# A change to a kernel

A Trainium2 kernel in Tile. Each change is traced through the code before it is run; then its result is given, and at the end why.

## The inputs

From the reference program:

~~~python
D_MODEL = 1024
BATCH = 1
SEQ = 2048
DEPTH = 1
GRID_W = 64
CTX_LEN = 256
N_HEADS_A = 8
HEAD_DIM_A = 128
WIDTH_A = N_HEADS_A * HEAD_DIM_A
QKV_CONV = 3
CHUNK = 64
WIDTH_B = 1024
N_GROUPS_B = 8
CONV_B = 3
N_DIR = 2
SPLIT_SIZES = (3 * WIDTH_A, WIDTH_A, 2 * N_DIR * N_HEADS_A, WIDTH_B, WIDTH_B, WIDTH_B, WIDTH_B, D_MODEL, D_MODEL)
IN_COLS = sum(SPLIT_SIZES)
DN_ALPHA = (2.0 * DEPTH) ** 0.25
DN_BETA = (8.0 * DEPTH) ** -0.25
LN_EPS = 1e-5
RMS_EPS = 1e-6
L2_EPS = 1e-6
kernel_name = "hybrid_gdn_shortconv_dit_block"
_first_inputs = setup_inputs
_drawn_inputs = setup_inputs
def setup_inputs(seed: int = 0) -> dict:
    key = jax.random.key(seed)
    ks = jax.random.split(key, 20)
    f32 = jnp.float32
    nrm = lambda k, shape, s: jax.random.normal(k, shape, f32) * s
    dt = jnp.exp(jax.random.uniform(ks[9], (DEPTH, N_DIR, N_HEADS_A), f32, np.log(1e-3), np.log(1e-1)))
    return {
        "x": nrm(ks[0], (BATCH, SEQ, D_MODEL), 1.0),
        "c": nrm(ks[1], (BATCH, D_MODEL), 1.0),
        "ctx": nrm(ks[2], (BATCH, CTX_LEN, D_MODEL), 1.0),
        "c_ctx": nrm(ks[3], (D_MODEL,), 1.0),
        "w_mod": nrm(ks[4], (DEPTH, D_MODEL, 3 * D_MODEL), 0.5 * D_MODEL ** -0.5),
        "b_mod": nrm(ks[5], (DEPTH, 3 * D_MODEL), 0.01),
        "w_in": nrm(ks[6], (DEPTH, D_MODEL, IN_COLS), D_MODEL ** -0.5),
        "b_in": nrm(ks[7], (DEPTH, IN_COLS), 0.01),
        "conv_qkv_w": nrm(ks[8], (DEPTH, QKV_CONV, 3 * WIDTH_A), QKV_CONV ** -0.5),
        "a_log": jnp.log(jax.random.uniform(ks[10], (DEPTH, N_DIR, N_HEADS_A), f32, 1.0, 16.0)),
        "dt_bias": dt + jnp.log(-jnp.expm1(-dt)),
        "o_norm_w": 1.0 + nrm(ks[11], (DEPTH, HEAD_DIM_A), 0.01),
        "conv_b_w": nrm(ks[12], (DEPTH, CONV_B, WIDTH_B), CONV_B ** -0.5),
        "conv_b_b": nrm(ks[13], (DEPTH, WIDTH_B), 0.01),
        "w_a": nrm(ks[14], (DEPTH, WIDTH_A, D_MODEL), DN_BETA * WIDTH_A ** -0.5),
        "w_b": nrm(ks[15], (DEPTH, WIDTH_B, D_MODEL), DN_BETA * WIDTH_B ** -0.5),
        "w_out": nrm(ks[16], (DEPTH, D_MODEL, D_MODEL), DN_BETA * D_MODEL ** -0.5),
        "ln_g": 1.0 + nrm(ks[17], (DEPTH, D_MODEL), 0.01),
        "ln_b": nrm(ks[18], (DEPTH, D_MODEL), 0.01),
    }
def setup_inputs(seed=0):
    import zlib
    import numpy as np
    out = dict(_first_inputs(seed))
    spreads = {}
    factors = {'ctx': 8.0,
     'c_ctx': 8.0,
     'b_mod': 8.0,
     'b_in': 8.0,
     'a_log': 8.0,
     'dt_bias': 5.424,
     'o_norm_w': 8.0,
     'conv_b_b': 8.0,
     'ln_g': 5.75,
     'ln_b': 5.802}
    for name, (base, spread) in spreads.items():
        noise = np.random.default_rng([zlib.crc32(name.encode()), seed]).standard_normal(out[name].shape)
        drawn = base * np.exp(spread * noise) if base else spread * noise
        out[name] = __import__('jax').numpy.asarray(drawn.astype(out[name].dtype))
    for name, factor in factors.items():
        out[name] = (out[name] * factor).astype(out[name].dtype)
    return out
def setup_inputs(seed=0):
    import zlib
    import numpy as np
    out = dict(_drawn_inputs(seed))
    spreads = {}
    factors = {'o_norm_w': 200.0,
     'conv_b_b': 200.0,
     'ln_g': 170.495,
     'ln_b': 180.538,
     'conv_b_w': 14.899,
     'w_b': 3.656}
    for name, (base, spread) in spreads.items():
        noise = np.random.default_rng([zlib.crc32(name.encode()), seed]).standard_normal(out[name].shape)
        drawn = base * np.exp(spread * noise) if base else spread * noise
        out[name] = __import__('jax').numpy.asarray(drawn.astype(out[name].dtype))
    for name, factor in factors.items():
        out[name] = (out[name] * factor).astype(out[name].dtype)
    return out
~~~

## The kernel

This version passes the check below. Parts that the changes do not touch are left out, as marked.

~~~python
from contextlib import ExitStack, contextmanager
import concourse.bass as bass
import concourse.tile as tile
from concourse import mybir
from concourse.masks import make_identity
F32 = mybir.dt.float32
FR = mybir.dt.float32r
AF = mybir.ActivationFunctionType
ALU = mybir.AluOpType
PSUM = bass.MemoryType.PSUM
DRAM = bass.MemoryType.DRAM
AXX = mybir.AxisListType.X
P = 128
D = 1024
KT = 8
H = 8
NX = 16
NCH = 18
L2_EPS = 1e-6
RMS_EPS = 1e-6
LN_EPS = 1e-5
DN_ALPHA = 2.0 ** 0.25
NEG = -1.0e30
FILL = lambda i: {-3: 24, -2: 84, -1: 56}[i] if i < 0 else 24 if i < 16 else 24 if i < 25 else 27
JOBS = [("b", t) for t in (1, 2, 0, 3)] + [("a", g) for g in range(4)]
ORDER, LATE = "1675243", "43"
GROUPS = [[6, 7, 8, 9], [4, 5, 10, 11], [2, 3, 12, 13], [0, 1, 14, 15]]
def bc(ap, n):
    return ap.to_broadcast([ap.shape[0], ap.shape[1], n])
class Kern:
    def __init__(self, tc):
        self.tc = tc
        self.nc = tc.nc
        self.es = ExitStack()
        self.due, self.tick, self.phase_of, self.pending, self.tail, self.yx = [], 0, {}, [], False, None
    def consts(self, pool, tmp):
        nc = self.nc
        ident = pool.tile([P, P], F32, name="ident")
        make_identity(nc, ident)
        self.ident = ident
        def blk(name, pat, sl, n, scale=None, **kw):
            t = pool.tile([P, n], F32, name=name)
            nc.vector.reduce_sum(t, sl(ident.rearrange(pat, **kw)), axis=mybir.AxisListType.XY if n == 1 else AXX)
            return t
        one = lambda name, b, lo, hi: blk(name, "p (a b) -> p a b", lambda v: v[:, :, lo:hi], 1, b=b)
# ... lines 46 to 65 stand in the diff
            mk = pool.tile([P, P], F32, name=f"mask{d}")
            nc.gpsimd.memset(mk, 0.0)
            nc.gpsimd.affine_select(out=mk, in_=mk, compare_op=ALU.is_ge, fill=NEG, base=0,
                                    pattern=[[st, P]], channel_multiplier=cm)
            self.mask.append(mk)
    def gdn_pools(self, es):
        tc = self.tc
        self.gb = self.pool(es, "gb", 2)
        self.g2 = es.enter_context(tc.tile_pool(name="g2", bufs=2, reuse_waits="tile"))
        self.g1 = es.enter_context(tc.tile_pool(name="g1", bufs=1, reuse_waits="tile"))
        self.pg = es.enter_context(tc.tile_pool(name="pg", bufs=2, space=PSUM, reuse_waits="tile"))
# ... lines 77 to 82 stand in the diff
        v["kT"] = self.gk.tile([P, H, P], F32, name="kT", bufs=3)
        nc.sync.dma_start(v["kT"], src["kT"])
        v["gcb"] = self.gb.tile([P, H, P], F32, name="gcb")
        nc.sync.dma_start(v["gcb"].rearrange("p h t -> p (h t)"), src["gc"])
    def visit_load_q(self, v):
        if v["latent"]:
            v["qT"] = self.g1.tile([P, H, P], F32, name="qT")
            self.nc.sync.dma_start(v["qT"], v["src"]["qT"])
    def visit_load2(self, v):
        nc, g2, d, ci = self.nc, self.g2, v["d"], v["n"]
        src = v["src"]
        v["kt"] = kt = g2.tile([P, H, P], F32, name="kt")
        nc.sync.dma_start(kt, src["k"])
        v["vh"] = g2.tile([P, H, P], F32, name="vh")
        nc.sync.dma_start(v["vh"], src["v"])
        nc.gpsimd.tensor_tensor(out=kt, in0=kt, in1=bc(v["kd8"].unsqueeze(2), P), op=ALU.mult)
    def visit_decay(self, v):
        nc, g2, d, ci = self.nc, self.g2, v["d"], v["n"]
        gcT = self.gc[:, ci, d * 8:d * 8 + 8]
        cj = self.cc[:, ci, d * 8:d * 8 + 8]
        gcb = v["gcb"]
        gl = gcb[:, :, 127 if d == 0 else 0]
        t8 = g2.tile([P, 8], F32, name="t8", bufs=4)
        nc.vector.scalar_tensor_tensor(out=t8, in0=gcT, scalar=-1.0, in1=gl, op0=ALU.mult, op1=ALU.add)
        nc.vector.tensor_scalar(out=t8, in0=t8, scalar1=0.0, scalar2=None, op0=ALU.min)
        v["kd8"] = kd8 = g2.tile([P, 8], F32, name="kd8", bufs=4)
        nc.scalar.activation(out=kd8, in_=t8, func=AF.Exp)
        nc.vector.tensor_tensor(out=kd8, in0=kd8, in1=cj, op=ALU.mult)
        v["d8"] = d8 = g2.tile([P, 8], F32, name="d8", bufs=4)
        nc.scalar.activation(out=d8, in_=gl, func=AF.Exp)
        if v["latent"]:
            v["qd"] = qd = g2.tile([P, H, P], F32, name="qd", bufs=3)
            nc.scalar.activation(out=qd, in_=gcb, func=AF.Exp)
            nc.gpsimd.tensor_tensor(out=qd, in0=qd, in1=v["qT"], op=ALU.mult)
        for h in range(H):
            nc.vector.scalar_tensor_tensor(out=gcb[:, h, :], in0=gcb[:, h, :], scalar=gcT[:, h:h + 1], in1=self.mask[d],
                                           op0=ALU.subtract, op1=ALU.min)
        nc.scalar.activation(out=gcb, in_=gcb, func=AF.Exp)
        v["cj"] = cj
    def gram(self, v, name, rhs):
        nc = self.nc
        v[name] = N = self.g2.tile([P, H, P], F32, name=name, bufs=2 if name == "N" else 3)
        kT, keep = v["kT"], v["keep"][name]
        if v["again"]:
            nc.sync.dma_start(N, keep)
            nc.vector.tensor_tensor(out=N, in0=N, in1=v["gcb"], op=ALU.mult)
            return
        for g in range(2):
            hs = slice(4 * g, 4 * g + 4)
            kk = self.pg.tile([P, 4, P], F32, name="gram")
            for h in range(4 * g, 4 * g + 4):
                nc.tensor.matmul(kk[:, h - 4 * g, :], kT[:, h, :], rhs[:, h, :], start=True, stop=True)
            if v["latent"]:
                kc = self.g1.tile([P, 4, P], F32, name="zat", bufs=2)
                co = self.cc[:, v["n"], 8 - 8 * v["d"]:16 - 8 * v["d"]]
                nc.scalar.copy(out=kc, in_=kk)
                nc.gpsimd.tensor_tensor(out=kc, in0=kc, in1=bc(co[:, hs].unsqueeze(2), P), op=ALU.mult)
                nc.sync.dma_start(keep[:, hs], kc)
# ... lines 141 to 172 stand in the diff
    def inv_w16(self, v):
        nc = self.nc
        wp = self.pi.tile([P, H, 32], F32, name="pinv")
# ... lines 176 to 185 stand in the diff
        dp = self.pi.tile([P, H, 32], F32, name="pinv")
        for h in range(H):
            for g in range(4):
                s = slice(32 * g, 32 * g + 32)
                nc.tensor.matmul(dp[s, h, :], v["w16"][s, h, :], r32[s, h, :], start=True, stop=True)
        cs = slice(16, 32) if d == 0 else slice(0, 16)
        nc.vector.scalar_tensor_tensor(out=r32[:, :, cs], in0=dp[:, :, cs], scalar=self.m16[d], in1=r32[:, :, cs],
                                       op0=ALU.mult, op1=ALU.add)
        nc.vector.transpose(self.fl(r32t), self.fl(r32))
        v["r64"] = r64 = g2.tile([P, H, 64], F32, name="r64")
        v["r64t"] = r64t = g2.tile([P, H, 64], F32, name="r64t", bufs=1)
        for hf in range(2):
            c = slice(32 * hf, 32 * hf + 32)
            nc.scalar.mul(out=r64[:, :, c], in_=r32, mul=self.m32[hf])
            nc.scalar.mul(out=r64t[:, :, c], in_=r32t, mul=self.m32[hf])
    def blocks(self, d, b):
        lo, hi = (0, 1) if d == 0 else (1, 0)
        return [(slice(2 * b * g + b * lo, 2 * b * g + b * lo + b), slice(2 * b * g + b * hi, 2 * b * g + b * hi + b))
                for g in range(P // (2 * b))]
    def inv_w32(self, v):
        nc = self.nc
        wp = self.pi.tile([P, H, 32], F32, name="pinv")
        v["w32"] = w32 = self.g2.tile([P, H, 32], F32, name="w32i", bufs=1)
        for p1, p2 in self.blocks(v["d"], 32):
            for h in range(H):
                nc.tensor.matmul(wp[p2, h, :], v["N"][p1, h, p2], v["r32t"][p1, h, :], start=True, stop=True)
        for _, p2 in self.blocks(v["d"], 32):
            with self.tc.high_priority(100):
                nc.scalar.copy(out=w32[p2], in_=wp[p2])
    def inv_d32(self, v):
        nc, d, r32, w32 = self.nc, v["d"], v["r32"], v["w32"]
        lo, hi = (0, 1) if d == 0 else (1, 0)
        dp = self.pi.tile([P, H, 32], F32, name="pinv")
        c1, c2 = slice(32 * lo, 32 * lo + 32), slice(32 * hi, 32 * hi + 32)
        blks = self.blocks(d, 32)
        for p1, p2 in blks:
            for h in range(H):
                nc.tensor.matmul(dp[p1, h, :], w32[p2, h, :], r32[p2, h, :], start=True, stop=True)
        for p1, _ in blks:
            nc.scalar.mul(out=v["r64"][p1, :, c2], in_=dp[p1], mul=-1.0)
        p1, p2 = blks[lo]
        dt = self.pi.tile([P, H, 32], F32, name="pinv")
        for h in range(H):
            nc.tensor.matmul(dt[p2, h, :], r32[p2, h, :], w32[p2, h, :], start=True, stop=True)
        nc.scalar.mul(out=v["r64t"][p2, :, c1], in_=dt[p2], mul=-1.0)
        v["R"] = R = self.g2.tile([P, H, P], F32, name="R")
        for hf in range(2):
            c = slice(64 * hf, 64 * hf + 64)
            nc.scalar.mul(out=R[:, :, c], in_=v["r64"], mul=self.m64[hf])
    def inv_w64(self, v):
        nc = self.nc
        (p1, p2), = self.blocks(v["d"], 64)
        wp = self.pi.tile([P, H, 64], F32, name="pinv")
        for h in range(H):
            nc.tensor.matmul(wp[p2, h, :], v["N"][p1, h, p2], v["r64t"][p1, h, :], start=True, stop=True)
        v["w64"] = self.g2.tile([P, H, 64], F32, name="w64", bufs=1)
        with self.tc.high_priority(100):
            nc.scalar.copy(out=v["w64"][p2], in_=wp[p2])
    def inv_d64(self, v):
# ... lines 245 to 249 left out
        nc.scalar.mul(out=v["R"][p1, :, p2], in_=dp[p1], mul=-1.0)
    def st_ks(self, v):
        if v["first"]:
# ... lines 253 to 262 left out
    def st_v(self, v, g):
        nc = self.nc
        ps = self.pst.tile([P, 4, P], F32, name="pst")
        for h in range(4 * g, 4 * g + 4):
            nc.tensor.matmul(ps[:, h - 4 * g, :], v["R"][:, h, :], v["vh"][:, h, :], start=True, stop=True)
        v["v2", g] = v2 = self.g2.tile([P, 4, P], F32, name="v2")
        with self.tc.high_priority(100):
            nc.scalar.copy(out=v2, in_=ps)
    def st_o(self, v, g):
        nc, S, v2 = self.nc, self.S[v["d"]], v["v2", g]
        if v["latent"]:
            po = self.pst.tile([P, 4, P], F32, name="pst")
            for h in range(4 * g, 4 * g + 4):
                j = h - 4 * g
                nc.tensor.matmul(po[:, j, :], v["qd"][:, h, :], S[:, h, :], start=True, stop=False)
                nc.tensor.matmul(po[:, j, :], v["QK"][:, h, :], v2[:, j, :], start=False, stop=True)
            v["o_cb"][0](g, po)
    def st_u(self, v, g):
        nc, S, v2 = self.nc, self.S[v["d"]], v["v2", g]
        pu = self.pst.tile([P, 4, P], F32, name="pst")
        for h in range(4 * g, 4 * g + 4):
            nc.tensor.matmul(pu[:, h - 4 * g, :], v["kt"][:, h, :], v2[:, h - 4 * g, :], start=True, stop=True)
        if v["first"]:
            nc.scalar.copy(out=S[:, 4 * g:4 * g + 4, :], in_=pu)
# ... lines 287 to 290 left out
    def load_w(self, src, c0, n=P):
        nc = self.nc
        raw = self.wp.tile([P, KT, n], F32, name="wraw", bufs=2)
        nc.sync.dma_start(raw, src[:, c0:c0 + n].rearrange("(k p) n -> p k n", p=P))
        return self.split_w(raw, n)
    def split_w(self, raw, n=P):
        wh = self.wp.tile([P, KT, n], FR, name="wh")
        wl = self.wp.tile([P, KT, n], FR, name="wl")
        self.split(wh, wl, raw, self.tail and self.nc.vector)
        return wh, wl
    def split(self, hi, lo, src, eng=None):
        self.nc.scalar.copy(out=hi, in_=src)
        (eng or self.nc.gpsimd).tensor_tensor(out=lo, in0=src, in1=hi.bitcast(F32), op=ALU.subtract)
    def dense(self, ps, w, a, msl=slice(None), nsl=slice(None)):
# ... lines 305 to 308 left out
            mm(ps, wh[:, k, msl], al[:, k, nsl], start=False, stop=False)
            mm(ps, wl[:, k, msl], ah[:, k, nsl], start=False, stop=(k == KT - 1))
    def build(self, I, out):
        tc, nc, es = self.tc, self.nc, self.es
        self.I = I
        x2 = I["x"][0]
        self.w_in = I["w_in"][0]
        cp = es.enter_context(tc.tile_pool(name="cp", bufs=1))
        dr = es.enter_context(tc.tile_pool(name="dr", bufs=1, space=DRAM))
        dt = lambda n, s: dr.tile(s, F32, name=n)
        lens = [512, 512, 512, 512, 256]
        self.t_d = [dt(f"td{i}", [7, P, 512]) for i in range(4)]
        self.qT_d = [dt(f"qTd{i}", [4, P, H, P]) for i in range(4)]
        self.kT_d = [dt(f"kTd{i}", [n // P, P, H, P]) for i, n in enumerate(lens)]
        self.k_d = [dt(f"kd{i}", [n // P, P, H, P]) for i, n in enumerate(lens)]
        self.v_d = [dt(f"vd{i}", [n // P, P, H, P]) for i, n in enumerate(lens)]
        self.yb_d = [dt(f"ybd{i}", [H, P, 512]) for i in range(4)]
        self.za_d = [dt(f"zad{i}", [4, P, H, P]) for i in range(4)]
        self.ga_d = [dt(f"gad{i}", [H, P, 512]) for i in range(4)]
        self.gb_d = [dt(f"gbd{i}", [H, P, 512]) for i in range(4)]
        self.mb_d = [dt(f"mbd{i}", [H, P, 512]) for i in range(4)]
        self.mg_d = [dt(f"mgd{i}", [H, P, 512]) for i in range(4)]
        self.ya_d = [dt(f"yad{i}", [H, P, 512]) for i in range(4)]
        self.o_d = [dt(f"od{i}", [P, H, P]) for i in range(NX)]
        self.kk_d = [dt(f"kkd{i}", [P, H, P]) for i in range(NX)]
        self.kq_d = [dt(f"kqd{i}", [P, H, P]) for i in range(NX)]
        self.gc_d = dt("gcd", [NCH, 16 * P])
        self.gate_d = dt("gated", [2, D])
        self.gc = cp.tile([P, NCH, 16], F32, name="gc")
        self.cc = cp.tile([P, NCH, 16], F32, name="cc")
        self.ngam = cp.tile([P, NCH, 16], F32, name="ngam")
        self.ssk = cp.tile([P, NCH, H], F32, name="ssk")
        self.ssq = cp.tile([P, NCH, H], F32, name="ssq")
        self.sqk = cp.tile([P, NCH, H], F32, name="sqk")
        self.eps_l2 = cp.tile([P, 1], F32, name="epsl2")
        nc.vector.memset(self.eps_l2, L2_EPS)
        nc.vector.memset(self.ssk, 0.0)
        self.eps_ln = cp.tile([P, 1], F32, name="epsln")
        nc.vector.memset(self.eps_ln, LN_EPS)
        e1, eb, ef, e2, ew = (ExitStack() for _ in range(5))
        self.projections(e1, eb, cp)
        eb.close()
        self.wp = self.pool(ew, "wp", 2, side="right")
        def settle():
            e1.close()
            self.pf = self.pool(ef, "pf", 2, space=PSUM)
            self.gdn_pools(e2)
        self.ek = ExitStack()
        fil = self.window(ew, settle)
        self.ek.close()
        e2.close()
        with ExitStack() as e3:
            self.final(e3, ew, x2, out[0], fil)
        ef.close()
        es.close()
    def pool(self, es, name, bufs=1, **kw):
        return es.enter_context(self.tc.tile_pool(name=name, bufs=bufs, reuse_waits="tile", **kw))
    def projections(self, es, eb, cp):
        nc, I = self.nc, self.I
# ... lines 368 to 376 left out
        with ExitStack() as em:
            ctx, xs = self.modulation(cp, self.pool(em, "wm", side="right"))
# ... lines 379 to 386 left out
        self.wp = self.pool(e1, "wp", 2, side="right")
# ... lines 388 to 395 left out
        for k in range(KT):
            self.turn_in(xs[0], k, 0, self.hb[0][k])
        for k in range(4):
            for kk in (k, k + 4):
                self.turn_in(xs[1], kk, 0, self.hb[1][kk])
# ... lines 401 to 407 left out
        steps = self.strassen(units)
# ... lines 409 to 411 left out
        raw = self.wp.tile([P, KT, P], F32, name="wraw")[:, :, 0:32]
# ... lines 413 to 421 left out
    def tokens_of(self, t):
        x = self.I["x"][0][t * 512:t * 512 + 512].rearrange("(b p) d -> b p d", p=P)
        at = None if t else [self.hb[1][2 * b:2 * b + 2] for b in range(4)]
        return [y for b in (0, 2) for y in self.tokens(self.st, [x[b], x[b + 1]], not t, at and at[b:b + 2])]
    def units(self, pair):
# ... lines 427 to 440 left out
        def add(c0, evac, bias=None):
            out.append(dict(c0=c0, evac=evac, bias=bias))
        def root():
            c = slice(8, 16) if pair else slice(0, NCH)
            nc.scalar.activation(out=self.sqk[:, c], in_=self.ssk[:, c], func=AF.Sqrt, bias=self.eps_l2)
        for kind, base in (("k", 8), ("v", 16), ("q", 0)):
            for h in range(0, H, 2):
                def evac(i, j, src, kind=kind, ct=base + h, h=h):
                    self.qkv_out(src, ct + i, kind, h + i, tts(j), 512)
                add((base + h) * P, evac)
# ... lines 451 to 458 left out
        def branch(m):
            xs, t = {}, {}
            col = lambda seg, i: bT[:, bcol(seg, m) + i:bcol(seg, m) + i + 1]
            c11 = lambda: ph["ev"].tile([P, 512], F32, name="c11")
            def evac_x(i, j, src):
                xs[i, j] = src
                if (i, j) == (0, 0):
                    xs[0, 0] = c11()
                    nc.scalar.activation(out=xs[0, 0], in_=src, func=AF.Identity, bias=col(0, 0))
            def evac_c(i, j, src):
                cx = src
                if (i, j) == (0, 0):
                    cx = xs[0, 0]
                    nc.vector.scalar_tensor_tensor(out=cx, in0=src, scalar=col(2, 0), in1=cx, op0=ALU.add, op1=ALU.mult)
                else:
                    nc.vector.tensor_tensor(out=cx, in0=src, in1=xs[i, j], op=ALU.mult)
# ... lines 475 to 496 left out
        first = len(out)
        for m in range(0, 8, 2):
            branch(m)
        out[first]["before"] = phase("b", open_b)
# ... lines 501 to 505 left out
        first = len(out)
# ... lines 507 to 520 left out
        out[first]["before"] = phase("g", open_g)
        if pair == 0:
            es = ExitStack()
            for q in range(4):
                def late(q=q):
                    if q == 0:
                        self.sp = self.pool(es, "sp")
                    xs = self.tokens(self.sp, [self.I["x"][0][r + q * P:r + q * P + P, :] for r in (1024, 1536)])
                    for k in range(4):
                        self.later(5 + k, lambda k=k: self.turn_pair(xs, q, k))
                out[first + 1 + 2 * q]["after"] = late
# ... lines 532 to 539 left out
    def prep_b(self, k):
        nc, hb = self.nc, self.hb
        b11, b12, b22, b21 = hb[0][k], hb[1][k], hb[1][k + 4], hb[0][k + 4]
        sub = lambda o, a, b: nc.vector.tensor_tensor(out=o, in0=a, in1=b, op=ALU.subtract)
        put = lambda c, src, eng=None: self.split(*self.B[c, k], src, eng)
# ... lines 545 to 555 left out
    def turn_pair(self, xs, q, k):
        nc = self.nc
        tp = self.pt.tile([P, 4, P], F32, name="pt")
        for i, (x, kk) in enumerate(((xs[0], k), (xs[1], k), (xs[1], k + 4), (xs[0], k + 4))):
            nc.tensor.transpose(tp[:, i, :], self.part(x, kk * P, P), self.ident)
# ... lines 561 to 563 left out
        for o, a, b in ((4, 1, 0), (1, 2, 1), (5, 2, 4), (6, 5, 3)):
            nc.vector.tensor_tensor(out=t[:, o], in0=t[:, a], in1=t[:, b], op=ALU.subtract)
# ... lines 566 to 581 left out
    def gate_rows(self, pool):
        nc, mm = self.nc, self.nc.tensor.matmul
        src = lambda i: self.I["w_mod"][0][i % KT * P:i % KT * P + P, 2048 + i // KT * 512:2560 + i // KT * 512]
        ps = last = None
        for i in range(17):
# ... lines 587 to 590 left out
            if last:
# ... lines 592 to 596 left out
                if k == KT - 1:
                    row = pool.tile([2, 512], F32, name="gw", bufs=2)
                    nc.scalar.copy(out=row, in_=ps)
# ... lines 600 to 604 left out
    def strassen(self, units):
# ... lines 606 to 608 left out
        def load(u):
            u["raw"] = []
            for kh in range(2):
                raw = ap.tile([P, 4, 256], F32, name=f"raw{kh}", bufs=2)
                nc.sync.dma_start(raw, self.w_in[512 * kh:512 * kh + 512, u["c0"]:u["c0"] + 256].rearrange("(k p) n -> p k n", p=P))
                u["raw"].append(raw)
        def sums(u, pool=nc.gpsimd):
# ... lines 616 to 618 left out
            for eng, o, a, b, op in ((pool, s1, a21, a22, ALU.add), (nc.vector, s2, s1, a11, ALU.subtract),
                                     (pool, s3, a11, a21, ALU.subtract), (nc.vector, s4, a12, s2, ALU.subtract)):
# ... lines 621 to 628 left out
        def product(u, c, ps, first, last):
            hi, lo = u["A"][c]
            for k in range(4):
                bh, bl = B[c, k]
                mm(ps, hi[:, k, :], bh, start=(first and k == 0), stop=False, skip_group_check=not first)
                mm(ps, hi[:, k, :], bl, start=False, stop=False, skip_group_check=not first)
                mm(ps, lo[:, k, :], bh, start=False, stop=(last and k == 3), skip_group_check=not first)
        def unit(u, nxt):
# ... lines 637 to 646 left out
            def combine(c, ps):
                if c == "1":
                    t["u2"] = tile("u2")
                    nc.scalar.copy(out=t["u2"], in_=ps)
# ... lines 651 to 661 left out
                elif c == "4":
                    stt(out=t["u3"], in0=t["u3"], scalar=b1, in1=ps, op0=ALU.add, op1=ALU.subtract)
# ... lines 664 to 667 left out
            for j, c in enumerate(ORDER):
# ... lines 669 to 682 left out
                else:
                    self.pending.append(post)
# ... lines 685 to 705 left out
        self.pending.append(units[-1]["close"])
    def later(self, n, fn):
        self.due.append((self.tick + n, fn))
# ... lines 709 to 714 left out
    def modulation(self, cp, wmp):
        nc, I = self.nc, self.I
        pt, pd, dma = self.pt, self.pd, nc.sync.dma_start
        cr = wmp.tile([16, P], F32, name="cr")
        dma(cr[0:8], I["c"][0].rearrange("(k p) -> k p", p=P))
        dma(cr[8:16], I["c_ctx"].rearrange("(k p) -> k p", p=P))
# ... lines 721 to 723 left out
        load = lambda k: dma(wm[k], I["w_mod"][0][k * P:(k + 1) * P, 0:2048])
        for k in range(6):
            load(k)
        rows = wmp.tile([P, 3, P], F32, name="rows")
        b_in = I["b_in"][0]
        nc.scalar.dma_start(rows[0:32, 0], b_in[0:4096].rearrange("(t p) -> t p", p=P))
        nc.scalar.dma_start(rows[32:80, 0], b_in[4128:10272].rearrange("(t p) -> t p", p=P))
        nc.scalar.dma_start(rows[0:72, 1], I["conv_qkv_w"][0].rearrange("w (t p) -> (w t) p", p=P))
        nc.scalar.dma_start(rows[72:96, 1], I["conv_b_w"][0].rearrange("w (t p) -> (w t) p", p=P))
        nc.scalar.dma_start(rows[96:104, 1], I["conv_b_b"][0].rearrange("(t p) -> t p", p=P))
        nc.scalar.dma_start(rows[104:105, 1], I["o_norm_w"])
        nc.scalar.dma_start(rows[0:24, 2], I["b_mod"][0].rearrange("(t p) -> t p", p=P))
        self.bab = cp.tile([32, 1], F32, name="bab")
        nc.scalar.dma_start(self.bab, b_in[4096:4128].unsqueeze(1))
# ... lines 738 to 740 left out
        ident = self.ident
        cst = pt.tile([P, 16], F32, name="pt")
        nc.tensor.transpose(cst, cr, ident[:16, :16])
# ... lines 744 to 752 left out
        nc.vector.tensor_tensor(out=cr4[:, :, 2:4], in0=ck, in1=cr4[:, :, 0:2].bitcast(F32), op=ALU.subtract)
        pr = [pd.tile([4, 512], F32, name="pd") for _ in range(4)]
        mm = nc.tensor.matmul
        sl = [slice(m * 512, (m + 1) * 512) for m in range(4)]
        for k in range(KT):
# ... lines 758 to 761 left out
            for m in range(4):
                if k in parts:
                    mm(pr[m], cr4[:, k, :], wh[:, sl[m]], start=False, stop=False)
                    mm(pr[m][0:2], cr4[:, k, 0:2], wl[:, sl[m]], start=False, stop=False)
                else:
                    mm(pr[m], cs4[:, k, :], wm[k][:, sl[m]], start=(k == 0), stop=(k == KT - 1))
# ... lines 768 to 770 left out
        for i, (n, t) in enumerate(((24, bmT), (80, self.biasT), (105, self.cvT))):
            i = (i + 2) % 3
            tp = pt.tile([P, n], F32, name="pt")
            nc.tensor.transpose(tp, rows[0:n, i], ident[:n, :n])
# ... lines 775 to 778 left out
        for m in range(4):
            if m % 2:
                nc.vector.tensor_copy(out=mrow[:, sl[m]], in_=pr[m])
            else:
                nc.scalar.copy(out=mrow[:, sl[m]], in_=pr[m])
        pmod = pt.tile([P, 16, 4], F32, name="pt")
        for m in range(16):
            nc.tensor.transpose(pmod[:, m, :], mrow[:, m * P:(m + 1) * P], ident[:4, :4])
        self.mods = mods = cp.tile([P, 16, 2], F32, name="mods")
        nc.vector.reduce_sum(mods, pmod.rearrange("p m (a s) -> p m s a", s=2), axis=AXX)
        nc.vector.tensor_tensor(out=mods, in0=mods, in1=bmT[:, 0:16].unsqueeze(2).to_broadcast([P, 16, 2]), op=ALU.add)
# ... lines 790 to 805 left out
    def tokens(self, pool, srcs, act=False, xs=None):
        nc, n = self.nc, len(srcs)
        xs = xs or [[pool.tile([P, D], F32, name="xt", bufs=None if pool is self.st else 2)] for _ in srcs]
        mv = pool.tile([P, n, 2], F32, name="lnmv", bufs=2)
        for b in range(n):
            w = D // len(xs[b])
            for i, x in enumerate(xs[b]):
                nc.sync.dma_start(x, srcs[b][:, i * w:i * w + w])
            st = pool.tile([P, 2, 6], F32, name="lnst", bufs=2)
            for i in range(2):
                nc.vector.bn_stats(st[:, i, :], self.part(xs[b], 512 * i, 512))
# ... lines 817 to 819 left out
        rs = self.rsqrt(pool, var)
        if act:
            nc.vector.scalar_tensor_tensor(out=var, in0=mv[:, :, 0], scalar=-1.0, in1=rs, op0=ALU.mult, op1=ALU.mult)
        for b in range(n):
            for x in xs[b]:
                if act:
                    nc.scalar.activation(out=x, in_=x, func=AF.Identity, scale=rs[:, b:b + 1], bias=var[:, b:b + 1])
                else:
                    nc.vector.tensor_scalar(out=x, in0=x, scalar1=mv[:, b, 0:1], scalar2=rs[:, b:b + 1],
                                            op0=ALU.subtract, op1=ALU.mult)
        return xs
# ... lines 831 to 842 left out
    def turn_in(self, xs, k, s, out):
        tp = (self.pd if s else self.pt).tile([P, len(xs), P], F32, name="pd" if s else "pt")
        for b in range(len(xs)):
            self.nc.tensor.transpose(tp[:, b, :], self.part(xs[b], k * P, P), self.ident)
# ... lines 847 to 857 left out
    def qkv_out(self, src, ct, kind, h, tt, n):
# ... lines 859 to 873 left out
        def turn():
            tp = self.pt.tile([P, 4, P], F32, name="pt")
            for b in range(nb):
                nc.tensor.transpose(tp[:, b, :], t[:, b * P:(b + 1) * P], self.ident)
            c0 = 4 * tt
            if kind == "v":
                tk = ev.tile([P, self.evn // P, P], F32, name="tk")
                nc.vector.tensor_tensor(out=tk[:, :nb], in0=tp[:, :nb], in1=bc(self.sqk[:, c0:c0 + nb, h:h + 1], P), op=ALU.mult)
                nc.sync.dma_start(self.v_d[tt][:, :, h, :].rearrange("b p c -> p b c"), tk[:, :nb])
            else:
                ss = self.ssk if kind == "k" else self.ssq
                jk = ev.tile([P, P], F32, name="jk", bufs=1)
                for b in range(nb):
                    nc.scalar.activation(out=jk, in_=tp[:, b, :], func=AF.Square, accum_out=ss[:, c0 + b, h:h + 1])
                if kind == "k":
                    tk = ev.tile([P, self.evn // P, P], F32, name="tk", bufs=self.evn // 256)
                    nc.scalar.copy(out=tk[:, :nb], in_=tp[:, :nb])
# ... lines 891 to 895 left out
    def load_ctx(self, ct):
        raw = self.wp.tile([P, KT, P], F32, name="wraw")
# ... lines 898 to 905 left out
    def logits_out(self, ps, tt, n):
# ... lines 907 to 909 left out
        def turn():
            tp = self.pt.tile([P, 4, 32], F32, name="pt")
            for b in range(n // P):
                nc.tensor.transpose(tp[:, b, :], ab[:, b * P:(b + 1) * P], self.ident[:32, :32])
# ... lines 914 to 933 left out
    def decays(self, g1):
        abT = self.abT
        nc, I = self.nc, self.I
        tl = lambda n: g1.tile([P, NCH, 16], F32, name=n)
# ... lines 938 to 942 left out
        rate = g1.tile([P, 16], F32, name="rate")
        dtb = g1.tile([P, 16], F32, name="dtb")
        rows = lambda t: t.unsqueeze(1).to_broadcast([P, NCH, 16])
        xg, y, z, p = tl("xg"), tl("gy"), tl("gz"), tl("gp")
        def logs():
# ... lines 948 to 950 left out
            tt(out=xg, in0=abT[:, :, 0:16], in1=rows(dtb), op=ALU.add)
# ... lines 952 to 963 left out
            stt(out=p, in0=p, scalar=-1.0, in1=rows(rate), op0=ALU.mult, op1=ALU.mult)
# ... lines 965 to 967 left out
            rk = g1.tile([P, NCH, 8], F32, name="rk")
# ... lines 969 to 972 left out
        def sums():
            gv = p.rearrange("p c (d h) -> p d c h", d=2)
            cs = self.pt.tile([P, 2, NCH, 8], F32, name="pt")
            for d in range(2):
                tr = g1.tile([P, P], F32, name=f"tri{d}")
                nc.gpsimd.memset(tr, 1.0)
                nc.gpsimd.affine_select(out=tr, in_=tr, compare_op=ALU.is_ge, fill=0.0, base=0,
                                        pattern=[[1 - 2 * d, P]], channel_multiplier=2 * d - 1)
                nc.tensor.matmul(cs[:, d], tr, gv[:, d], start=True, stop=True)
            nc.vector.tensor_copy(out=self.gc.rearrange("p c (d h) -> p d c h", d=2), in_=cs)
            nc.scalar.activation(out=self.ngam, in_=self.gc, func=AF.Exp)
            ts(self.ngam, self.ngam, -1.0, ALU.mult)
        def turn():
            flat = self.gc.rearrange("p c h -> p (c h)")
            for i in range(3):
                tp = self.pt.tile([96, P], F32, name="pt")
                nc.tensor.transpose(tp, flat[:, 96 * i:96 * i + 96], self.ident)
                row = g1.tile([96, P], F32, name="gcrow", bufs=2)
# ... lines 991 to 993 left out
    def window(self, es, settle):
        tc, nc, I = self.tc, self.nc, self.I
# ... lines 996 to 1000 left out
        def feed(src, k, eng=None):
# ... lines 1002 to 1012 left out
        def evac_a(gi, m, ps):
# ... lines 1014 to 1016 left out
            for i in range(2):
                c = ch[2 * i]
                sl = slice((c % 4) * P, (c % 4) * P + 256)
# ... lines 1020 to 1076 left out
        def src(d, n):
            tt, b = n // 4, n % 4
            s = dict(kT=self.kT_d[tt][b], k=self.k_d[tt][b], v=self.v_d[tt][b],
                     gc=self.gc_d[n, d * 1024:(d + 1) * 1024].partition_broadcast(P))
            if tt < 4:
                s["qT"] = self.qT_d[tt][b]
            return s
        order = [[16, 17] + list(range(16)), [17, 16] + list(range(15, -1, -1))]
        late = []
        def o_cb(n, again):
            op = {}
            def ahead():
                for g in range(2 if again else 0):
                    op[g] = self.g1.tile([P, 4, P], F32, name="op", bufs=2)
                    nc.sync.dma_start(op[g], self.o_d[n][:, 4 * g:4 * g + 4])
            def cb(g, po):
                hs = slice(4 * g, 4 * g + 4)
                ot = self.g1.tile([P, 4, P], F32, name="ot", bufs=3)
                if not again:
                    nc.scalar.copy(out=ot, in_=po)
                    nc.sync.dma_start(self.o_d[n][:, hs], ot)
                else:
                    nc.vector.tensor_tensor(out=ot, in0=po, in1=op[g], op=ALU.add)
                    late.append((n, hs, ot))
            return cb, ahead
        vs, seen = [], set()
# ... lines 1103 to 1109 stand in the diff
        nv = len(vs)
        fil = fillers()
        def dense(n):
            for _ in range(n):
                if next(fil, None):
                    return
        with tc.manual_schedule(engines={mybir.EngineType.PE}):
            for i in range(-3, nv):
                get = lambda k: vs[i + k] if 0 <= i + k < nv else None
                v0, v1, v2, v3 = get(0), get(1), get(2), get(3)
                nd = FILL(i)
                part = [nd * 4 // 26, nd * 4 // 26, nd * 10 // 26]
                part = part + [nd - sum(part)] if i >= -1 else [0, 0, 0, nd]
                if v0:
                    self.st_ks(v0)
                    v0["o_cb"][1]()
                if v3:
# ... lines 1127 to 1132 stand in the diff
                if v2 and v2["again"]:
                    dense(8)
                if v3:
                    self.visit_load_q(v3)
                if v1:
# ... lines 1138 to 1143 stand in the diff
                dense(part[0])
                if v0:
                    self.st_o(v0, 0)
                    self.st_u(v0, 0)
                if v1:
                    self.inv_w32(v1)
                if v0:
                    self.st_o(v0, 1)
                if v1:
                    self.inv_d32(v1)
                dense(part[1])
                if v0:
                    self.st_u(v0, 1)
                if v1:
                    self.inv_w64(v1)
                dense(part[2])
                if v1:
                    self.inv_d64(v1)
                if i == -3:
# ... lines 1163 to 1169 stand in the diff
                    n, parts = late[0][0], [late.pop(0)[1:], late.pop(0)[1:]]
                    self.norm(n, parts)
                    self.norm_out(n, parts)
                    done.add(n)
            for n, hs, o in late:
                if hs.start == 0:
                    self.norm(n, [x[1:] for x in late if x[0] == n])
                    self.norm_out(n, [x[1:] for x in late if x[0] == n])
                    done.add(n)
            return fil
    def rsqrt(self, pool, x):
        nc = self.nc
        shp = list(x.shape)
        y = pool.tile(shp, F32, name="nry", bufs=2)
        t = pool.tile(shp, F32, name="nrt", bufs=1)
        I32 = mybir.dt.int32
        nc.vector.tensor_scalar(out=y.bitcast(I32), in0=x.bitcast(I32), scalar1=-0.5, scalar2=float(0x5F3759DF), op0=ALU.mult, op1=ALU.add)
        for _ in range(3):
            nc.vector.scalar_tensor_tensor(out=t, in0=y, scalar=-0.5, in1=y, op0=ALU.mult, op1=ALU.mult)
            nc.vector.tensor_tensor(out=t, in0=t, in1=x, op=ALU.mult)
            nc.vector.scalar_tensor_tensor(out=y, in0=t, scalar=1.5, in1=y, op0=ALU.add, op1=ALU.mult)
        return y
    def norm(self, n, parts):
        nc = self.nc
        g1, g2 = self.g1, self.g2
        ms = g2.tile([P, H], F32, name="ms")
        for hs, o in parts:
            for j in range(4):
                jk = g1.tile([P, P], mybir.dt.bfloat16, name="jk")
                nc.scalar.activation(out=jk, in_=o[:, j, :], func=AF.Square, accum_out=ms[:, hs.start + j:hs.start + j + 1])
        e8 = g2.tile([P, H], F32, name="e8")
        nc.vector.tensor_scalar(out=e8, in0=self.ssq[:, n, :], scalar1=L2_EPS, scalar2=RMS_EPS * P, op0=ALU.add, op1=ALU.mult)
        nc.vector.scalar_tensor_tensor(out=ms, in0=ms, scalar=1.0 / P, in1=e8, op0=ALU.mult, op1=ALU.add)
        ms = self.rsqrt(g2, ms)
        for hs, o in parts:
            for j in range(4):
                nc.scalar.mul(out=o[:, j, :], in_=o[:, j, :], mul=ms[:, hs.start + j:hs.start + j + 1])
    def norm_out(self, n, parts):
        nc, g1 = self.nc, self.g1
        gi, = [g for g in range(4) if n in GROUPS[g]]
        sl = slice(GROUPS[gi].index(n) * P, GROUPS[gi].index(n) * P + P)
        for hs, o in parts:
            za = g1.tile([P, 4, P], F32, name="zat", bufs=2)
            nc.sync.dma_start(za, self.za_d[n // 4][n % 4][:, hs, :])
            tp = self.pg.tile([P, 4, P], F32, name="gram")
            for j in range(4):
                nc.tensor.transpose(tp[:, j, :], o[:, j, :], self.ident)
            nc.vector.scalar_tensor_tensor(out=za, in0=tp, scalar=self.cvT[:, 104:105], in1=za, op0=ALU.mult, op1=ALU.mult)
            nc.sync.dma_start(self.ya_d[gi][hs, :, sl].rearrange("h p t -> p h t"), za)
    def final(self, es, ew, x2, out2, fil):
        nc, I = self.nc, self.I
# ... lines 1221 to 1238 left out
        rows = rp.tile([3, D], F32, name="rows")
        ones = rp.tile([3, P], F32, name="ones")
        nc.vector.memset(ones, 1.0)
        nc.sync.dma_start(rows[0:2], self.gate_d)
        nc.sync.dma_start(rows[2:3], I["b_mod"][:, 2048:3072])
        go(24)
        for hf in range(2):
            cs = slice(512 * hf, 512 * hf + 512)
            pg = bank()
            mm(pg, ones, rows[:, cs], start=True, stop=True)
            nc.scalar.mul(out=gate[:, cs], in_=pg, mul=0.5)
        er.close()
        self.yx = self.pool(eo, "yx")
        def operands():
# ... lines 1253 to 1257 left out
            sub = lambda o, x, y: vec.tensor_tensor(out=o, in0=x, in1=y, op=ALU.subtract)
# ... lines 1259 to 1261 left out
            for k in range(4):
                b11, b12, b22, b21 = b4 = [b.pop((k, i)) for i in range(4)]
                put = lambda c, src, eng=None: self.split(*B[c, k], src, eng)
                for i, t in enumerate(b4):
                    cs = slice(512, D) if i in (1, 2) else slice(0, 512)
                    (gp if i % 2 else vec).tensor_tensor(out=t, in0=t, in1=gate[:, cs], op=ALU.mult)
# ... lines 1268 to 1297 left out
        A, raw, src = {}, {}, {}
# ... lines 1299 to 1308 left out
        def sums(u, eng):
# ... lines 1310 to 1313 left out
            for e, o, a, b, op in ((eng, s1, a21, a22, ALU.add), (vec, s2, s1, a11, ALU.subtract),
                                   (eng, s3, a11, a21, ALU.subtract), (vec, s4, a12, s2, ALU.subtract)):
# ... lines 1316 to 1322 left out
        vec.tensor_tensor(out=s2, in0=s2, in1=src["1"], op=ALU.subtract)
# ... lines 1324 to 1327 left out
        pools.append(self.pool(es, "o1"))
# ... lines 1329 to 1337 left out
        for u, (gi, p) in enumerate(units):
# ... lines 1339 to 1344 left out
            t = op.tile([P, 2, D], F32, name="to")
# ... lines 1346 to 1351 left out
            def put(i, j):
# ... lines 1353 to 1361 left out
                for j in range(2):
                    cs = slice(512 * j, 512 * j + 512)
                    o = part(t, i, j)
                    stt(out=o, in0=o, scalar=mv[:, 0:1], in1=lng[:, cs], op0=ALU.subtract, op1=ALU.mult)
                    stt(out=o, in0=o, scalar=mv[:, 1:2], in1=lnb[:, cs], op0=ALU.mult, op1=ALU.add)
                    nc.sync.dma_start(out2[n + i * P:n + i * P + P, cs], o)
            kept = {}
            for j, c in enumerate(ORDER):
# ... lines 1370 to 1372 left out
                first = c not in "23"
                for k in range(4):
                    bh, bl = B[c, k]
                    mm(ps, hi[:, k, :], bh, start=(first and k == 0), stop=False, skip_group_check=not first)
                    mm(ps, hi[:, k, :], bl, start=False, stop=False, skip_group_check=not first)
                    mm(ps, lo[:, k, :], bh, start=False, stop=(k == 3), skip_group_check=not first)
                if c == "1":
                    nc.scalar.copy(out=u2, in_=ps)
# ... lines 1381 to 1393 left out
                elif c == "4":
                    tt(out=u3, in0=u3, in1=ps, op=ALU.subtract)
# ... lines 1396 to 1421 left out
~~~

## The check

Each version is built for the chip and then run in the instruction-level simulator with its race detector on. The run must end, and the outputs must be finite and agree with the reference within bounds. A version can fail by a data race, a semaphore race, a deadlock, NaN or inf, wrong values, a read of memory that it has not written, or a refusal by the build. The simulator fills memory that was never written with NaN and refuses most reads of bytes that still belong to an earlier tile. Tile gives a tile its slot at its first write; tiles of one tag take their slots in the order in which the code first writes them, while other ready work may be reordered; a deadlock over slots is found when the kernel is built.

## Change 1, to the kernel above

~~~diff
--- before.py
+++ after.py
@@ -46,20 +46,6 @@
         self.m16 = [one("m16l", 32, 0, 16), one("m16h", 32, 16, 32)]
         self.m32 = [one("m32l", 64, 0, 32), one("m32h", 64, 32, 64)]
         self.m64 = [one("m64l", 128, 0, 64), one("m64h", 128, 64, 128)]
-        i16 = pool.tile([P, 16], F32, name="i16")
-        nc.vector.reduce_sum(i16, ident.rearrange("p (a b) -> p b a", b=16), axis=AXX)
-        self.i16 = i16
-        io = tmp.tile([P, 16], F32, name="io16")
-        nc.gpsimd.iota(io, pattern=[[1, 16]], base=0, channel_multiplier=0, allow_small_or_imprecise_dtypes=True)
-        idx = tmp.tile([P, 1], F32, name="idx16")
-        pr = tmp.tile([P, 16], F32, name="pr16")
-        nc.vector.tensor_tensor(out=pr, in0=i16, in1=io, op=ALU.mult)
-        nc.vector.reduce_sum(idx, pr, axis=AXX)
-        self.tri16 = []
-        for d, op in ((0, ALU.is_gt), (1, ALU.is_lt)):
-            t = pool.tile([P, 16], F32, name=f"tri{d}")
-            nc.vector.tensor_scalar(out=t, in0=io, scalar1=idx, scalar2=None, op0=op)
-            self.tri16.append(t)
         self.mask = []
         for d in range(2):
             cm, st = (-1, 1) if d == 0 else (1, -1)
@@ -77,6 +63,12 @@
         self.pi = es.enter_context(tc.tile_pool(name="pi", bufs=2, space=PSUM, reuse_waits="tile"))
         self.pst = es.enter_context(tc.tile_pool(name="pst", bufs=2, space=PSUM, reuse_waits="tile"))
         self.S = [self.g1.tile([P, H, P], F32, name=f"S{d}") for d in range(2)]
+        self.X = [self.g1.tile([64, 16, 48], F32, name=f"X{i}") for i in range(2)]
+        for x in self.X:
+            self.nc.gpsimd.memset(x, 0.0)
+        self.eye16 = self.g1.tile([64, 16, 16], F32, name="eye16")
+        self.nc.gpsimd.memset(self.eye16, 0.0)
+        self.nc.gpsimd.memset(self.eye16.rearrange("p r c -> p (r c)")[:, 0:256:17], 1.0)
     def visit_load(self, v):
         nc, g2 = self.nc, self.g2
         src = v["src"]
@@ -141,32 +133,30 @@
             for h in range(4 * g, 4 * g + 4):
                 nc.vector.scalar_tensor_tensor(out=N[:, h, :], in0=kk[:, h - 4 * g, :], scalar=v["cj"][:, h:h + 1],
                                                in1=v["gcb"][:, h, :], op0=ALU.mult, op1=ALU.mult)
-    def inv_base(self, v):
-        nc, g2, d, N = self.nc, self.g2, v["d"], v["N"]
-        v["n32"] = n32 = g2.tile([P, H, 32], F32, name="n32")
-        for g in range(4):
-            s = slice(32 * g, 32 * g + 32)
-            nc.scalar.mul(out=n32[s], in_=N[s, :, s], mul=-1.0)
-        n16 = g2.tile([P, H, 16], F32, name="n16")
-        rows = lambda t: t.unsqueeze(1).to_broadcast([P, H, 16])
-        nc.scalar.mul(out=n16, in_=n32[:, :, 0:16], mul=self.m16[0])
-        nc.vector.scalar_tensor_tensor(out=n16, in0=n32[:, :, 16:32], scalar=self.m16[1], in1=n16, op0=ALU.mult, op1=ALU.add)
-        nc.vector.tensor_tensor(out=n16, in0=n16, in1=rows(self.tri16[d]), op=ALU.mult)
-        R = g2.tile([P, H, 16], F32, name="R16")
-        nc.gpsimd.tensor_copy(out=R, in_=rows(self.i16))
-        rb = g2.tile([P, H, 16], F32, name="rb")
+    def inv_gather(self, v):
+        v["blk"] = blk = self.g2.tile([64, 16, 16], F32, name="blk")
+        for b in range(8):
+            s = slice(16 * b, 16 * b + 16)
+            self.nc.sync.dma_start(blk[8 * b:8 * b + 8].rearrange("h r c -> r h c"), v["N"][s, :, s])
+    def inv_solve(self, v):
+        nc, g2, d, blk = self.nc, self.g2, v["d"], v["blk"]
+        v["X"] = X = self.X[v["at"] % 2]
+        nc.gpsimd.tensor_copy(out=X[:, :, 16:32], in_=self.eye16)
         for i in (range(15, 0, -1) if d == 0 else range(0, 15)):
-            c0, c1 = (i, 16) if d == 0 else (0, i + 1)
-            w = c1 - c0
-            rbv = rb.rearrange("p h c -> p (h c)")[:, 0:H * w].rearrange("p (h c) -> p h c", c=w)
-            nc.vector.stream_shuffle(rbv, R[:, :, c0:c1], [i] * 16 + [16 + i] * 16)
-            nc.vector.tensor_tensor(out=rbv, in0=rbv, in1=bc(n16[:, :, i:i + 1], w), op=ALU.mult)
-            nc.vector.tensor_tensor(out=R[:, :, c0:c1], in0=R[:, :, c0:c1], in1=rbv, op=ALU.add)
+            rs, cs = (slice(0, i), slice(i, 16)) if d == 0 else (slice(i + 1, 16), slice(0, i + 1))
+            xs = slice(16 + cs.start, 16 + cs.stop)
+            nr, w = rs.stop - rs.start, cs.stop - cs.start
+            pr = g2.tile([64, 64], F32, name="pr")[:, 0:nr * w].rearrange("p (r c) -> p r c", c=w)
+            nc.vector.tensor_tensor(out=pr, in0=blk[:, rs, i:i + 1].to_broadcast([64, nr, w]),
+                                    in1=X[:, i:i + 1, xs].to_broadcast([64, nr, w]), op=ALU.mult)
+            nc.vector.tensor_tensor(out=X[:, rs, xs], in0=X[:, rs, xs], in1=pr, op=ALU.subtract)
         v["r32"] = r32 = g2.tile([P, H, 32], F32, name="r32")
-        for hf in range(2):
-            nc.scalar.mul(out=r32[:, :, 16 * hf:16 * hf + 16], in_=R, mul=self.m16[hf])
-        v["r32t"] = r32t = g2.tile([P, H, 32], F32, name="r32t")
-        nc.vector.transpose(self.fl(r32t), self.fl(r32))
+        for b in range(8):
+            c = 16 - 16 * (b % 2)
+            nc.sync.dma_start(r32[16 * b:16 * b + 16], X[8 * b:8 * b + 8, :, c:c + 32].rearrange("h r c -> r h c"))
+    def inv_turn(self, v):
+        v["r32t"] = r32t = self.g2.tile([P, H, 32], F32, name="r32t")
+        self.nc.vector.transpose(self.fl(r32t), self.fl(v["r32"]))
     @staticmethod
     def fl(t):
         return t.rearrange("p h c -> p (h c)")
@@ -176,10 +166,10 @@
         for h in range(H):
             for g in range(4):
                 s = slice(32 * g, 32 * g + 32)
-                nc.tensor.matmul(wp[s, h, :], v["n32"][s, h, :], v["r32t"][s, h, :], start=True, stop=True)
+                nc.tensor.matmul(wp[s, h, :], v["N"][s, h, s], v["r32t"][s, h, :], start=True, stop=True)
         v["w16"] = self.g2.tile([P, H, 32], F32, name="w16", bufs=1)
         with self.tc.high_priority(100):
-            nc.scalar.copy(out=v["w16"], in_=wp)
+            nc.scalar.mul(out=v["w16"], in_=wp, mul=-1.0)
     def inv_d16(self, v):
         nc, g2 = self.nc, self.g2
         d, r32, r32t = v["d"], v["r32"], v["r32t"]
@@ -1103,7 +1093,7 @@
         for s in range(18):
             for d in range(2):
                 n = order[d][s]
-                vs.append(dict(d=d, n=n, latent=n < 16, first=s == 0, src=src(d, n), o_cb=o_cb(n, n < 16 and n in seen),
+                vs.append(dict(at=len(vs), d=d, n=n, latent=n < 16, first=s == 0, src=src(d, n), o_cb=o_cb(n, n < 16 and n in seen),
                                again=n < 16 and n in seen,
                                keep=dict(N=self.kk_d[n], QK=self.kq_d[n]) if n < 16 else dict(N=None, QK=None)))
                 seen.add(n)
@@ -1127,6 +1117,7 @@
                     self.visit_load(v3)
                 if v1:
                     self.visit_load2(v1)
+                    self.inv_turn(v1)
                     self.inv_w16(v1)
                 if v2 and v2["latent"]:
                     self.gram(v2, "QK", v2["qT"])
@@ -1138,6 +1129,8 @@
                     self.inv_d16(v1)
                 if v3:
                     self.visit_decay(v3)
+                if v2:
+                    self.inv_solve(v2)
                 if v0:
                     self.st_v(v0, 0)
                     self.st_v(v0, 1)
@@ -1163,7 +1156,7 @@
                     dense(part[3])
                 if v3:
                     self.gram(v3, "N", v3["kT"])
-                    self.inv_base(v3)
+                    self.inv_gather(v3)
                 if i > -3:
                     dense(part[3])
                 while late and late[0][0] != v0["n"]:
~~~

### Trace

1. The diff, hunk by hunk.
 - `consts`: `i16`, `io16`, `idx16`, `pr16` and the two `tri16` tiles go.
 - `gdn_pools`: adds `X0`, `X1` as [64, 16, 48], and `eye16` as [64, 16, 16], all in `g1` and filled on GpSimd.
 - `inv_base` becomes `inv_gather` (8 DMAs, N to `blk`), `inv_solve` (Vector elimination in X, then 8 DMAs to `r32`) and `inv_turn` (`r32t`).
 - `inv_w16`: the stationary operand becomes `v["N"][s, h, s]`, and the sign moves to the copy out of PSUM.
 - Visit records gain `at`.
 - `window`: turn is placed at v1, solve at v2 and gather at v3.

2. Does anything still read the removed names? The printed readers of `self.i16`, `self.tri16` and `v["n32"]` were `inv_base` and `inv_w16`, both rewritten. The `tri{d}` tiles in `decays` belong to another pool and are local. This closes for the printed lines.

3. Persistent tiles. `memset(x, 0.0)` writes all 48 columns. The solve rewrites only columns 16:32 with `eye16`, then updates `xs`, which lies inside 16:32, so the borders stay zero. The slice `0:256:17` gives 0, 17, ..., 255, which is 16 diagonal elements. `eye16` is therefore fully written before use.

4. Elimination, d = 0. `mask[0]` keeps j - p >= 0, so N is upper triangular with its diagonal.
 - First trip, i = 15: `rs` = 0:15, `cs` = 15:16, 15 products.
 - Middle trip, i = 8: `rs` = 0:8, `cs` = 8:16, 64 products, exactly the width of `pr`.
 - Last trip, i = 1: 1 x 15.
 - Row i takes updates only from larger indices, so it is final when read. `blk[:, rs, i]` is strictly above the diagonal, so the removed `tri16` mask is not needed.

5. Elimination, d = 1. Trip i = 0 has rows 1:16 and column 0:1. Trip i = 7 has 8 x 8 = 64. Trip i = 14 has row 15:16 and columns 0:15. Strictly lower entries are used. The old negated addition and the new subtraction agree.

6. Does the placement into `r32` match? For even b, `c` = 16 takes X columns 16:48, the block and then zeros. For odd b, `c` = 0 takes columns 0:32, zeros and then the block. That matches the old scaling by `m16`, if the DMA addresses follow the intended indices.

7. Sign in `inv_w16`. Previously (-N)^T r32t was copied. Now N^T r32t is copied with `mul=-1.0`. The operands lie on partitions s in both cases and the output is `wp[s]`. ScalarE reads PSUM and writes SBUF, which is legal. Closed.

8. Lifetimes.
 - Visit 0: gather at i = -3, solve at i = -2, turn and `inv_w16` at i = -1.
 - N has `bufs=2`. At trip i, v1 and v2 hold the slots, and v3's N comes after v1's `inv_w64`, which was already a reader of N. The earlier read in `inv_w16` lengthens nothing.
 - `blk` has two slots and lives for one trip.
 - `r32` has two slots. v2's is written while v1's is live, and v0's had its last read in `inv_d32` one trip earlier. That release is already behind on the manually ordered PE stream, so no slot cycle appears.
 - `X[at % 2]` is rewritten two visits later. The GpSimd copy has a tracked dependence on the DMAs that read it.

9. Neighbours on the engines. Vector multiply and subtract alternate through `pr` with tracked dependencies. Every SBUF input of these starts at partition 0, so the different-quadrant hang does not arise. `inv_turn` reads `r32` after eight DMAs with tracked completion. GpSimd touches SBUF only.

10. Space. New bytes per partition: 6144 for X, 1024 for `eye16`, 2048 for `blk`, 512 for `pr`, total 9728. Removed: 2048 for `n32`, 1024 each for `n16`, `R16` and `rb`, plus 192 of constants, about 5.2 KiB. The net is roughly +4.3 KiB. The other pools are partly left out, so no total can be formed.

11. The gather's access patterns. The destination is `blk[8 * b:8 * b + 8].rearrange("h r c -> r h c")`. `blk` has partitions of 256 elements.
 - Destination: dim 0 is r, step 16 elements inside a partition, count 16. Dim 1 is h, step one partition (256 in flat indexing), count 8. Dim 2 is c, step 1, count 16.
 - Source `N[s, :, s]`: dim 0 is r, one partition per step. Dim 1 is h, step 128 elements. Dim 2 is c.
 - Is the partition of the destination in dim 0? It is not: h is dim 1.

12. Can a reordering cure it? With h leading, `blk` has its partition first, but then N has its partition r in dim 1. The transfer moves partition r to a free offset and free index h to a partition, so in any common order one side has its partition outside dim 0. No DRAM tensor stands between the two.

13. The scatter has the same shape on the other side. `X[8 * b:8 * b + 8, :, c:c + 32].rearrange("h r c -> r h c")` has dim 0 = r with step 48 elements, dim 1 = h with one partition of 768 elements, and dim 2 = 32 elements. `r32[16 * b:16 * b + 16]` is partition first. Here the source is the transposed side.

14. What does the rule say? "DMA: Bandwidth & Descriptors" in the Trainium skill says that an SBUF-side pattern takes its partition from dim 0 only, that later whole-partition steps are applied inside that partition's row, and that the compiler rejects the plain transposed form (NCC_IBIR661/662). The `r h c` view is transposed in that sense: its leading dim is a free dim and the partition follows. The page exempts destinations walked through a shape register, and these are static slices. The other printed DMAs that rearrange to partition first (`v_d` and `ya_d`, for example) do so on the DRAM side.

15. If the form got through the build, the chip's reading would put h = 1 at 1024 bytes past h = 0 in the same partition, beyond `blk`'s 1024-byte row. Partitions 8b+1 and up of `blk` would never be written before `inv_solve` reads them. If addresses were read flat, steps 4 to 8 show a correct algorithm and the version would pass. The printed lines do not settle which reading the builder and simulator take.

16. Weighing. The arithmetic, slots and pipeline placement close. The one open place is the pair of partition-transposing SBUF-to-SBUF DMAs. It is met first at build time as a refused access pattern, then as a read of unwritten `blk` bytes if it is built. The forecast is a refusal by the build, with a substantial chance of a pass should the transfer be addressed flat.

Verdict before the run: the build refuses it (chance of passing: 47 in 100).

### Result

The version was refused by the build.

~~~text
ValueError: I-15585: neuron-cc cannot compile the DMA traced at kernel.py:140. Its destination access pattern on blk_15584 is [[16, 16], [256, 8], [1, 16]] ([step, count] in elements, after Bass reshaped it to match the other side), starting at element 0. Dim 0 has a step of 16, but dim 0 on SB visits partitions, which are 256 elements apart in this tensor. To stay inside one partition, make that partition dim 0 with a count of 1 and put the steps in later dims, for example tile[p : p + 1, :].rearrange("o (a b) -> o a b", b=...). To visit several partitions, step a multiple of 256 elements, or issue one DMA for each step of dim 0.
  line 1413, in kernel: r = _run(nc, [arrays], core_ids=[0])
~~~

## Trying a fix

Steps 11 and 14 found this fault in the gather. The refused destination on `blk`, [[16, 16], [256, 8], [1, 16]], leads with r at step 16, while partitions lie 256 elements apart. Step 13 covers the same slip in the `X` scatter, so both transfers need a DRAM stop.

~~~diff
--- before.py
+++ after.py
@@ -138,5 +138,6 @@
         for b in range(8):
             s = slice(16 * b, 16 * b + 16)
-            self.nc.sync.dma_start(blk[8 * b:8 * b + 8].rearrange("h r c -> r h c"), v["N"][s, :, s])
+            self.nc.sync.dma_start(self.blk_d[v["at"]][8 * b:8 * b + 8].rearrange("h r c -> r h c"), v["N"][s, :, s])
+        self.nc.sync.dma_start(blk, self.blk_d[v["at"]])
     def inv_solve(self, v):
         nc, g2, d, blk = self.nc, self.g2, v["d"], v["blk"]
@@ -151,8 +152,10 @@
                                     in1=X[:, i:i + 1, xs].to_broadcast([64, nr, w]), op=ALU.mult)
             nc.vector.tensor_tensor(out=X[:, rs, xs], in0=X[:, rs, xs], in1=pr, op=ALU.subtract)
+        xd = self.X_d[v["at"]]
+        nc.sync.dma_start(xd, X)
         v["r32"] = r32 = g2.tile([P, H, 32], F32, name="r32")
         for b in range(8):
             c = 16 - 16 * (b % 2)
-            nc.sync.dma_start(r32[16 * b:16 * b + 16], X[8 * b:8 * b + 8, :, c:c + 32].rearrange("h r c -> r h c"))
+            nc.sync.dma_start(r32[16 * b:16 * b + 16], xd[8 * b:8 * b + 8, :, c:c + 32].rearrange("h r c -> r h c"))
     def inv_turn(self, v):
         v["r32t"] = r32t = self.g2.tile([P, H, 32], F32, name="r32t")
@@ -323,4 +326,6 @@
         self.kk_d = [dt(f"kkd{i}", [P, H, P]) for i in range(NX)]
         self.kq_d = [dt(f"kqd{i}", [P, H, P]) for i in range(NX)]
+        self.blk_d = [dt(f"blkd{i}", [64, 16, 16]) for i in range(2 * NCH)]
+        self.X_d = [dt(f"Xd{i}", [64, 16, 48]) for i in range(2 * NCH)]
         self.gc_d = dt("gcd", [NCH, 16 * P])
         self.gate_d = dt("gated", [2, D])
~~~

Every SBUF side now leads with its partition, and only DRAM views are permuted. Each of the 36 visits has its own two DRAM tiles, so none is rewritten, and Tile orders each write before its reads. Eight writes cover all of `blk_d`; `X` carries its zero borders along. SBUF use does not grow over change 1, but its net 4.3 KiB has not yet been shown to fit, which is the main risk. Chance of passing: 77 in 100.

The patched version passed the check.

The run confirms that the patched version builds, fits and ends within bounds in the simulator; it was not run on a chip. The patch cures the fault for the check and keeps the gather, solve and turn split. It gives up the direct SBUF-to-SBUF transfers: each way now passes through DRAM, with nine DMAs for eight. Both detours ran together, so the scatter's need for its own is not proven. Nor does the fault force a DRAM stop, as was said before the run: the message also offers to split the transfer, and smaller DMAs that keep each SBUF side's partition in dim 0 are another way, which was not run. The printed lines show no further place to mend.

## Why change 1 failed

The deciding rule, as the message puts it, is that dim 0 of an SBUF-side DMA pattern visits partitions, so to visit several partitions it has to step whole partitions. The message states it, and the Trainium skill's page "DMA: Bandwidth & Descriptors" says the same of transposed forms. Before the change, `inv_base` used no DMA: its ScalarE copies and `stream_shuffle` left each head on the free axis, so no head index had to become a partition.

On a chip. The build refuses this version, so no program exists and nothing reaches a chip.

The trace in hindsight. The forecast was right, by the real cause; steps 11, 12 and 14 decide it and hold. The space figures recount: 9728 bytes added, 5312 removed, 4416 net. Step 10 rightly left the space total open, since pools are left out; the patched version fits.

The result settles the doubt of steps 15 and 16 over which reading the builder takes: it refuses that view outright. Step 15's pass under flat addressing stays not run. The scatter of step 13 has the same form on its source side. The build stopped at the gather, so a refusal of the scatter is likely but not run, and the patched version no longer has it.

To carry over. When a change adds a DMA between two SBUF tiles that swaps a partition axis with a free axis, write both patterns as [step, count] and check that dim 0 of each visits the partitions, in whole partition steps or with a count of 1, and that no later dim steps partitions. If one side fails this, look for a DRAM tile between them that carries the permutation, or for smaller DMAs of which each passes it.
